# Transformer layer: latent attention, gated pooling, output projection, residual and layer norm

A Trainium2 kernel in Tile, and a series of changes to it. Each change is traced through the code, then its result is given.

Calls through `self.E` are recorded rather than issued: `note` derives dependencies from the tile regions that each call reads and writes, `schedule` gives each operation a start time and each tile a slot, and `issue` replays the calls in start order. Most matrix products run as three terms over a high and a low part of each operand and accumulate in PSUM. `out_projection` works on eight blocks of 128 rows, `z[0]` to `z[7]`, each with a `lo` and a `hi` half of 512 columns; it loads the residual input, scales it by `ALPHA` and adds or subtracts the products. `norm` then normalizes each block, with statistics either from `bn_stats` entries in `stats` or from ScalarE accumulators, keeps its scalars in eight columns of `small` chosen by `s % 4`, and stores the block to `out`.

## The inputs

The reference program's inputs, by name, type and shape:

~~~text
x: float32 [1, 1024, 1024]
positions: int32 [1, 1024]
w_in: float32 [1024, 2368]
q_norm_g: float32 [512]
w_uq: float32 [512, 768]
kv_norm_g: float32 [256]
w_ukv: float32 [256, 1024]
pool_w: float32 [4, 128, 128]
pool_scale: float32 [512]
w_out: float32 [1024, 1024]
ln_g: float32 [1, 1024]
ln_b: float32 [1, 1024]
~~~

## The kernel

This version passes the check below. Parts that the changes do not touch are left out, as marked.

~~~python
import heapq
from contextlib import ExitStack
from fractions import Fraction
import concourse.bass as bass
import concourse.tile as tile
from concourse import mybir
BF16 = mybir.dt.bfloat16
F32 = mybir.dt.float32
F32R = mybir.dt.float32r
I32 = mybir.dt.int32
AF = mybir.ActivationFunctionType
ALU = mybir.AluOpType
AX = mybir.AxisListType
P = 128
S = 1024
KD = 8
NH = 4
NB = S // P
SCALE = 192.0 ** -0.5
ALPHA = 2.0 ** 0.25
RMS_EPS = 1e-6
LN_EPS = 1e-5
NEG = -(2.0 ** 120)
PI = 3.14159265358979
WINDOWS = (2, 4, 8, 16)
N_BIG = 41
N_F32 = 13
LOADED = 18300.0
SCRATCH = 1024
UNIT_ORDER = (2, 3, 4, 0, 6, 5, 1, 7)
SIDE_AT = (9, 12, 16, 28, 20, 22, 25, 29)
WO_AT = (2, 3, 4, 5)
TAIL = (0, 320, 512, 768, 1024)
LAG = 3
PS_KINDS = {
    "a2": (0, (0, 1)), "a1": (0, (2, 3, 4, 5)),
    "x2": (1, (1,)), "x1": (1, (2, 3, 4, 5, 0)),
    "p2": (2, (0, 1)), "p1": (2, (2, 3, 4, 5)),
    "o1": (3, (2, 3, 4, 5, 0, 1)),
}
C_ID, C_ONE, C_INV, C_CNT, C_HALF, C_END = 0, 128, 256, 257, 272, 280
C_MASK, C_ALL = 280, 408
def two_pi_parts():
    digits = "3.14159265358979323846264338327950288419716939937510582097494459230781640628620899"
    pi = Fraction(digits.replace(".", "")) / 10 ** (len(digits) - 2)
    rest, parts = 1 / (2 * pi), []
    for _ in range(5):
        e = 0
        while rest * Fraction(2) ** e < 2 ** 11:
            e += 1
        part = Fraction(int(rest * Fraction(2) ** e)) / Fraction(2) ** e
        parts.append(float(part))
        rest -= part
    return parts
# ... lines 55 to 57 left out
class Issue:
    def __init__(self, plan, eng, real):
        self.plan, self.eng, self.real = plan, eng, real
    def __getattr__(self, method):
        def note(*args, **kw):
            self.plan.note(self.eng, method, getattr(self.real, method), args, kw)
        return note
class Planner:
    ENGINES = ("tensor", "vector", "scalar", "gpsimd", "sync")
    LAT = {
        ("tensor", "vector"): 200, ("tensor", "scalar"): 200, ("scalar", "vector"): 135, ("vector", "scalar"): 200,
        ("vector", "tensor"): 235, ("scalar", "tensor"): 270, ("gpsimd", "tensor"): 210,
    }
    def __init__(self, nc, tc, plan):
        self.tc, self.plan = tc, plan
        self.ops, self.access, self.pool_of, self.pools, self.avail = [], {}, {}, {}, {}
        self.preset, self.tracked, self.static = {}, set(), None
        for e in self.ENGINES:
            setattr(self, e, Issue(self, e, getattr(nc, e)))
    def tile(self, pool, kind, count, shape, dt):
        names = self.pools.setdefault(kind, (count, []))[1]
        k = len(names)
        if self.plan is None:
            tag = f"plan{shape[1]}" if kind in PS_KINDS else kind
            t = pool.tile(shape, dt, tag=tag, bufs=1, name=f"{kind}_{k}")
        elif kind in PS_KINDS:
            b = PS_KINDS[kind][1][self.plan["slot"][kind, k]]
            t = pool.tile([P, 2, 512] if b < 2 else [P, 512], dt, tag=f"place{b}", bufs=1, name=f"{kind}_{k}")
            if b < 2 and len(shape) == 2:
                t = t[:, 0, :]
        elif kind == "f":
            t = self.static[self.plan["slot"][kind, k]]
        else:
            t = pool.tile(shape, dt, tag=f"{kind}_{self.plan['slot'][kind, k]}", bufs=1, name=f"{kind}_{k}")
# ... lines 92 to 94 left out
    @staticmethod
    def cols(ap):
        n = 1
        for _, c in ap.ap[1:]:
            n *= c
        return n
    @staticmethod
    def region(ap):
        row = 1
        for d in ap.tensor.shape[1:]:
            row *= d
        if bass.MemoryType.PSUM in str(ap.space):
            return ap.tensor.name, 0, P, 0, row
        p0, c0 = divmod(ap.offset, row)
        return ap.tensor.name, p0, p0 + ap.ap[0][1], c0, c0 + 1 + sum((n - 1) * st for st, n in ap.ap[1:])
    def cost(self, eng, method, args, kw, reads, out):
        c = self.cols(out)
        psum = any(bass.MemoryType.PSUM in str(v.space) for v in reads + [out])
        if eng == "sync":
            return 630.0 if all("SB" in str(v.space) for v in reads + [out]) else 430.0
        if eng == "tensor":
            if method == "transpose":
                return 108.5
            dt = args[1].dtype
            if dt == F32:
                return max(4 * c / 2.4, 212.0)
            return (4 if dt == F32R and c < 256 else 1) * c / 2.4 + (13.5 if dt == F32R else 1)
        if eng == "vector":
            n = max([self.cols(v) for v in reads] + [c])
            if method == "memset":
                return 60 + n / 8
            if method in ("tensor_copy", "tensor_scalar") and not psum:
                return 66 + 0.58 * n
            return 69 + 1.0417 * n + (62 if method == "scalar_tensor_tensor" else 0)
        if eng == "scalar":
            return (51 if psum else 94) + 0.833 * c + (280 if "accum_out" in kw else 0)
        if method == "memset":
            return 142.0
        if method == "tensor_scalar":
            return 244 + 0.833 * c
        if method == "tensor_copy":
            return 100 + 3.4 * c
        if kw.get("op") == ALU.pow:
            return 264 + 200 * c
        return 148 + 2.105 * c
    def note(self, eng, method, fn, args, kw):
        o = Op()
        o.i, o.eng, o.call = len(self.ops), eng, (fn, args, kw)
        reads, writes = [], []
        for j, v in list(enumerate(args)) + list(kw.items()):
            if hasattr(v, "tensor") and hasattr(v, "offset"):
                (writes if j in ("out", "accum_out") or (j == 0 and "out" not in kw) else reads).append(v)
        o.cost = self.cost(eng, method, args, kw, reads, writes[0])
        o.move = 4 * self.cols(writes[0]) * writes[0].ap[0][1] / 332.0 if eng == "sync" else 0
        fun = args[2] if method == "activation" else None
        o.table = fun if fun in (AF.Silu, AF.Exp, AF.Sin) else None
        o.deps, o.tiles, o.from_ = set(), [], 0.0
        for v, wr in [(v, False) for v in reads] + [(v, True) for v in writes]:
            space = str(v.space)
            if "SB" not in space and bass.MemoryType.PSUM not in space and v.tensor.name not in self.tracked:
                continue
            name, p0, p1, c0, c1 = self.region(v)
            for a, b, t in self.avail.get(name, ()):
                if a < c1 and c0 < b:
                    o.from_ = max(o.from_, t)
            kept = []
            for a in self.access.get(name, []):
                j, q0, q1, d0, d1, w = a
                if q0 < p1 and p0 < q1 and d0 < c1 and c0 < d1 and j != o.i:
                    if wr or w or (bass.MemoryType.PSUM in space and self.ops[j].eng != eng):
                        o.deps.add(j)
                        if wr and p0 <= q0 and q1 <= p1 and c0 <= d0 and d1 <= c1:
                            continue
                kept.append(a)
            self.access[name] = kept + [(o.i, p0, p1, c0, c1, wr)]
            if name not in o.tiles:
                o.tiles.append(name)
        self.ops.append(o)
    def schedule(self, t0):
# ... lines 174 to 187 left out
        spare = {
            k: [(t0, q) for q in range(n) if k != "f" or q not in held]
            for k, (n, _) in self.pools.items() if k not in PS_KINDS
        }
        bank = [t0] * 6
        queue = {k: sorted((t for t in names if t in first), key=first.get) for k, (_, names) in self.pools.items()}
        slot = {t: q for t, (_, q) in self.preset.items()}
        free = dict.fromkeys(self.ENGINES, t0)
        waiting = {e: [o for o in ops if o.eng == e and not o.open] for e in self.ENGINES}
        dma_free, table = LOADED, None
        def fresh(o):
            return sorted((t for t in o.tiles if t in self.pool_of and t not in slot), key=first.get)
        def place(k):
            c = [(bank[b], q) for q, b in enumerate(PS_KINDS[k][1]) if bank[b] is not None]
            return min(c) if c else None
        def when(o):
            t = max(o.ready, free[o.eng])
            need = {}
            for x in fresh(o):
                need.setdefault(self.pool_of[x], []).append(x)
            for k, xs in need.items():
                if k in PS_KINDS and queue[k][:1] != xs:
                    return None
                if k in PS_KINDS:
                    stage = PS_KINDS[k][0]
                    if any(queue[j] for j in queue if j in PS_KINDS and PS_KINDS[j][0] < stage):
                        return None
                    p = place(k)
                    if p is None:
                        return None
                    t = max(t, p[0] + 100)
                    continue
                if len(spare[k]) < 1 + max(queue[k].index(x) for x in xs):
                    return None
                t = max(t, heapq.nsmallest(len(xs), spare[k])[-1][0] + 100)
            return t
        for _ in ops:
            best = None
            for e in self.ENGINES:
                c = [(t, o) for t, o in ((when(o), o) for o in waiting[e]) if t is not None]
                if c:
                    soon = min(t for t, _ in c)
# ... lines 230 to 232 left out
            t, o = best
            waiting[o.eng].remove(o)
            o.start, o.end = t, t + o.cost
            if o.table and o.table != table:
                table = o.table
                o.end += 1283
            free[o.eng] = o.end
            if o.move:
                dma_free = max(dma_free, t + 1600) + o.move
# ... lines 242 to 250 left out
            for x in o.tiles:
                if x in left:
                    left[x] -= 1
                    if not left[x] and self.pool_of[x] in PS_KINDS:
                        bank[PS_KINDS[self.pool_of[x]][1][slot[x]]] = o.end + 100
                    elif not left[x]:
                        heapq.heappush(spare[self.pool_of[x]], (o.end + 100, slot[x]))
            for q in follow[o.i]:
                if q.eng == o.eng and not o.move:
                    lat = 0 if o.eng == "tensor" else 60
                else:
                    lat = self.LAT.get((o.eng, q.eng), 205)
                q.ready = max(q.ready, o.end + lat)
                q.open -= 1
                if not q.open:
                    waiting[q.eng].append(q)
        return {
            "end": max(o.end for o in ops),
# ... lines 269 to 271 left out
    def issue(self):
        last = {}
        for _, o in sorted(zip(self.plan["start"], self.ops), key=lambda x: (x[0], x[1].i)):
            fn, args, kw = o.call
            ins = fn(*args, **kw).ins
            if o.eng in last:
                self.tc.add_manual_dep(
                    ins, last[o.eng],
                    mybir.DependencyInfo(mybir.DependencyClass.NoSync, mybir.DependencyReason.DATA),
                    reason="planned order",
                )
            last[o.eng] = ins.name
class Acc:
    def __init__(self, tiles):
        self.tiles = tiles
        if len(tiles) == 1:
            self.parts = [(tiles[0].rearrange("p a b -> p (a b)"), slice(0, 1024))]
        else:
            self.parts = [(tiles[0], slice(0, 512)), (tiles[1], slice(512, 1024))]
        self.banks = [(self.bank(n), slice(n * 512, n * 512 + 512)) for n in range(2)]
    def bank(self, n):
        return self.tiles[0][:, n, :] if len(self.tiles) == 1 else self.tiles[n]
class Layer:
    def __init__(self, ctx, tc, d, out, plans):
        self.tc, self.nc, self.d, self.out, self.plans = tc, tc.nc, d, out, plans
        c = ctx.enter_context(tc.tile_pool(name="const", bufs=1))
        man = ctx.enter_context(tc.tile_pool(name="man", bufs=1))
        self.cst = c.tile([P, C_END], F32, name="cst")
        self.prm = c.tile([P, 10], F32, name="prm")
        self.pp = c.tile([93, 2, 11], I32, name="pp")
        self.cmp = c.tile([93, 11], F32, name="cmp")
        self.viol = c.tile([93, 1], F32, name="viol")
        self.flag = c.tile([1, 1], I32, name="flag")
        self.warm = c.tile([P, 256], BF16, name="warm")
        self.one = c.tile([93, 1], F32, name="one")
        self.maskf = c.tile([P, 128], F32, name="maskf")
        self.small = c.tile([P, 96], F32, name="small")
        self.stats = c.tile([P, 36], F32, name="stats")
        self.ones_r = c.tile([P, 128], F32R, name="ones_r")
        self.r_parts = c.tile([P, 8], F32R, name="r_parts")
        self.lohi = c.tile([P, 2, 8], F32, name="lohi")
        self.m = [man.tile([P, S], F32, name=f"m{i}") for i in range(N_F32)]
        dram = ctx.enter_context(tc.tile_pool(name="spill", bufs=1, space=bass.MemoryType.DRAM))
        self.silu_d = [dram.tile([P, S], F32, name=f"silu_d{i}") for i in range(4)]
        self.trig_d = dram.tile([32, 2, S], F32, name="trig_d")
        self.wt_d = [dram.tile([P, 4 * 512], F32, name=f"wt_d{i}") for i in range(4)]
        self.yb_d = [dram.tile([P, S], F32, name=f"yb_d{i}") for i in range(4)]
# ... lines 319 to 324 left out
    def start(self):
# ... lines 326 to 335 left out
        nc.vector.memset(self.one, 1.0)
        nc.scalar.copy(self.stats[:1, 0:1], self.one[:1, :])
        nc.vector.tensor_tensor(out=self.cmp, in0=self.pp[:, 0, :], in1=self.pp[:, 1, :], op=ALU.is_ge)
        nc.vector.tensor_reduce(out=self.viol, in_=self.cmp, axis=AX.X, op=ALU.add)
        with self.tc.tile_pool(name="psf", bufs=1, space=bass.MemoryType.PSUM) as pf:
            wu = pf.tile([P, 256], F32, name="warmup")
            for _ in range(12):
                nc.tensor.matmul(wu, self.warm[:, 0:128], self.warm, start=True, stop=True)
            ps = pf.tile([1, 1], F32, name="psflag")
# ... lines 345 to 349 left out
    def w_first(self, k):
        return self.m[8 + k // 3][:, (k % 3) * 320 : (k % 3) * 320 + 320]
    def sub(self, o, a, b):
        self.E.vector.tensor_tensor(out=o, in0=a, in1=b, op=ALU.subtract)
    def mul(self, o, a, b):
        self.E.vector.tensor_tensor(out=o, in0=a, in1=b, op=ALU.mult)
    def add(self, o, a, b):
        self.E.vector.tensor_tensor(out=o, in0=a, in1=b, op=ALU.add)
    def low(self, lo, src, hi, pool=False):
        eng = self.E.gpsimd if pool else self.E.vector
        eng.tensor_tensor(out=lo, in0=src, in1=hi.bitcast(F32), op=ALU.subtract)
    def split(self, h, l, src, pool=False):
        self.E.scalar.copy(h, src)
        self.low(l, src, h, pool)
    def split_acc(self, h, l, acc):
        for f, c in acc.parts:
            self.E.scalar.copy(h[:, c], f)
            self.low(l[:, c], f, h[:, c])
    def T(self, dt=F32R):
        return self.E.tile(self.big, "b", N_BIG, [P, S], dt)
    def F(self):
        return self.E.tile(None if self.plans else self.big, "f", N_F32, [P, S], F32)
    def acc(self):
        if self.stage == 1:
            return Acc([self.E.tile(self.ps, "x2", 1, [P, 2, 512], F32)])
        self.n_acc += 1
        if self.n_acc % 2:
            return Acc([self.E.tile(self.ps, "ap"[self.stage // 2] + "2", 2, [P, 2, 512], F32)])
        return Acc([self.bank(), self.bank()])
    def bank(self):
        kind = ("a1", "x1", "p1", "o1")[self.stage]
        return self.E.tile(self.ps, kind, len(PS_KINDS[kind][1]), [P, 512], F32)
    def mm(self, acc, w, x, nk, wk):
        for k in range(nk):
            for s, (a, b) in enumerate(((w[0], x[0][k]), (w[0], x[1][k]), (w[1], x[0][k]))):
                for n in range(2):
                    self.E.tensor.matmul(
                        acc.bank(n), a[:, wk(k)], b[:, n * 512 : n * 512 + 512],
                        start=(k == 0 and s == 0), stop=(k == nk - 1 and s == 2),
                    )
    def run(self, ctx, full):
# ... lines 391 to 393 left out
        self.big = ctx.enter_context(tc.tile_pool(name=f"big_{tag}", bufs=1))
        self.ps = ctx.enter_context(tc.tile_pool(name=f"ps_{tag}", bufs=1, space=bass.MemoryType.PSUM))
# ... lines 396 to 420 left out
    PAIRS = (("a2", "a3"), ("u0", "g0"), ("u1", "g1"), ("u2", "g2"), ("u3", "g3"), ("q0", "q1"), ("q2", "q3"), ("kv0", "kv1"))
    W_IN = [n for p in PAIRS for n in p]
    def load(self, src):
        t = self.F()[:, : src.shape[1]]
        self.E.sync.dma_start(t, src)
        return t
    def load_split(self, src):
        raw, t = self.load(src), (self.T(), self.T())
        self.split(*t, raw)
        return t
    def load_pair(self, i):
        if i < len(self.PAIRS):
            self.raw[i] = [self.load(self.d["w_in"][self.W_IN.index(n)]) for n in self.PAIRS[i]]
# ... lines 434 to 458 left out
        def product(bank, a, b, first=True):
            for k in range(4):
                for s, (p, q) in enumerate(((0, 0), (0, 1), (1, 0))):
                    E.tensor.matmul(
                        bank, left[a][p][:, k * 128 : k * 128 + 128], right[b][k][q],
                        start=(first and k == 0 and s == 0), stop=(k == 3 and s == 2), skip_group_check=not first,
                    )
# ... lines 466 to 498 left out
        def put(name, j, raw):
            h, l = self.T(), self.T()
            self.split(h, l, raw)
            right.setdefault(name, []).extend((h[:, c], l[:, c]) for c in (lo, hi))
# ... lines 503 to 555 left out
            def mm(j, s, n):
                if j == 2:
                    a, x, last = narrow, s, 1
                else:
                    a, x, last = (wh, wh, wl)[s][:, j * 128 : j * 128 + 128], (0, 1, 0)[s], 2
                E.tensor.matmul(
                    accs[j].bank(n), a, self.xs[k][n][x],
                    start=(k == 0 and s == 0), stop=(k == KD - 1 and s == last),
                )
# ... lines 565 to 591 left out
    def tables(self):
        E = self.E
# ... lines 594 to 603 left out
        E.vector.tensor_copy(fr, posi)
        E.vector.tensor_scalar(out=ang, in0=fr, scalar1=self.inv, scalar2=None, op0=ALU.mult)
        E.vector.tensor_copy(ah, ang)
        self.low(al, ang, ah)
        first = True
        for c in INV_2PI:
            for a in (ah.bitcast(F32), al.bitcast(F32)):
                E.vector.tensor_scalar(out=ints, in0=a, scalar1=c, scalar2=None, op0=ALU.mult)
                E.vector.scalar_tensor_tensor(
                    out=turns if first else fr, in0=a, scalar=c, in1=ints, op0=ALU.mult, op1=ALU.subtract
                )
                if not first:
                    self.add(turns, turns, fr)
                first = False
# ... lines 618 to 624 left out
    def spread(self):
        E = self.E
        sc = self.sc.rearrange("p (a c) -> p a c", a=2)
        for c in range(4):
            E.sync.dma_start(self.trig_d[:, :, 256 * c : 256 * c + 256], sc[32 * c : 32 * c + 32])
        self.sin4, self.cos4 = self.F(), self.F()
        for i, t in enumerate((self.sin4, self.cos4)):
            E.sync.dma_start(t, self.trig_d[:, i, :].unsqueeze(0).to_broadcast([4, 32, S]))
    def rstd(self, squares, inv_n, dst, mult=None):
        E, tmp = self.E, self.small[:, 80:88]
        h, l, own = self.T(), self.T(), self.F()
# ... lines 636 to 648 left out
        E.vector.tensor_reduce(out=tmp, in_=own.rearrange("p (b c) -> p b c", c=128), axis=AX.X, op=ALU.add)
        E.vector.tensor_scalar(out=tmp, in0=tmp, scalar1=inv_n, scalar2=RMS_EPS, op0=ALU.mult, op1=ALU.add)
        E.gpsimd.tensor_tensor(out=dst, in0=tmp, in1=self.half, op=ALU.pow)
        if mult is not None:
            E.vector.tensor_scalar(out=dst, in0=dst, scalar1=mult, scalar2=None, op0=ALU.mult)
    def kv_norm_a(self):
        r_kv = self.small[:, 0:8]
        self.rstd(self.kv_sq, 1.0 / 256, r_kv)
# ... lines 657 to 660 left out
        for t, r in zip(self.diag, (r_h.bitcast(F32), r_l)):
# ... lines 662 to 665 left out
            )
    def kv_norm_b(self):
        E, acc = self.E, self.acc()
        for i, t in enumerate(self.diag):
# ... lines 670 to 674 left out
        for t in range(2):
            raw = self.kv_raw[t]
            for f, c in acc.parts:
                E.vector.scalar_tensor_tensor(
                    out=raw[:, c], in0=raw[:, c], scalar=self.prm[:, 4 + t : 5 + t], in1=f, op0=ALU.mult, op1=ALU.mult
                )
            h, l = self.T(), self.T()
# ... lines 682 to 697 left out
    def pool_window(self, g):
# ... lines 699 to 703 left out
        while step < w:
            o = bufs[i % 2]
            i += 1
            self.add(o[:, step:], cur[:, step:], cur[:, : S - step])
            E.gpsimd.tensor_copy(o[:, :step], cur[:, :step])
            cur, step = o, step * 2
        pl = self.F()
        E.vector.scalar_tensor_tensor(out=pl, in0=cur, scalar=1.0 / w, in1=u, op0=ALU.mult, op1=ALU.subtract)
        head = small[:, 16 : 16 + w - 1]
        self.mul(head, cur[:, : w - 1], self.cnt[:, : w - 1])
# ... lines 714 to 716 left out
    def pool_mix(self, g):
        acc = self.acc()
        h, l = self.pooled[g]
        self.mm(acc, self.wpool, ([h], [l]), 1, lambda k: slice(g * 128, g * 128 + 128))
        y = self.silu_b.pop(g)
        for f, c in acc.parts:
            self.E.vector.scalar_tensor_tensor(
                out=y[:, c], in0=f, scalar=self.prm[:, 6 + g : 7 + g], in1=y[:, c], op0=ALU.mult, op1=ALU.mult,
            )
        self.E.sync.dma_start(self.yb_d[g], y)
    def split_queries(self):
# ... lines 728 to 730 left out
        for j in range(4):
# ... lines 732 to 736 left out
            E.vector.scalar_tensor_tensor(
                out=l, in0=raw, scalar=g, in1=h.bitcast(F32), op0=ALU.mult, op1=ALU.subtract
            )
            E.scalar.activation(sq if j else self.q_sq, raw, AF.Square)
            if j:
                self.add(self.q_sq, sq, self.q_sq)
    def in_projection(self):
        E = self.E
# ... lines 745 to 781 left out
        self.stage = 2
    def up_projections(self):
        E = self.E
        w = {0: self.load_split(self.d["w_uq"][1])}
        self.q, self.k = [], []
        def uq(acc, w, j):
            o = (j % 2) * 512
            self.mm(acc, w, self.cq, 4, lambda k: slice(o + k * 128, o + k * 128 + 128))
        def head(h):
            acc = self.acc()
            uq(acc, w[h // 2], h)
            self.q.append((self.T(), self.T()))
            self.split_acc(*self.q[h], acc)
        w[1] = self.load_split(self.d["w_uq"][2])
        head(0)
        self.kv_norm_a()
        w_r = self.load_split(self.d["w_uq"][0])
        head(1)
        self.kv_norm_b()
        t1, t2 = self.acc(), self.acc()
        uq(t1, w_r, 0)
        uq(t2, w_r, 1)
        ra, rb, rc, rd = (self.F() for _ in range(4))
        cos4, sin4 = self.cos4, self.sin4
        for f, c in t1.parts:
            self.mul(ra[:, c], f, cos4[:, c])
            self.mul(rc[:, c], f, sin4[:, c])
        for f, c in t2.parts:
            self.mul(rb[:, c], f, sin4[:, c])
            self.mul(rd[:, c], f, cos4[:, c])
        self.sub(ra, ra, rb)
        self.add(rc, rc, rd)
        parts = []
        for r in (ra, rc):
            parts.append((self.T(), self.T()))
            self.split(*parts[-1], r)
        self.k_rope()
        w_uk = self.load_split(self.d["w_uk"])
# ... lines 820 to 839 left out
    def v_tile(self, t):
        E, acc = self.E, self.acc()
        w = self.w_uv
        for n in range(2):
            s0 = (2 * t + n) * 128
            for k in range(2):
                for s, (a, b) in enumerate(((0, 0), (0, 1), (1, 0))):
                    E.tensor.matmul(
                        acc.bank(n), self.ck[a][k][:, s0 : s0 + 128], w[b][:, k * 512 : k * 512 + 512],
                        start=(k == 0 and s == 0), stop=(k == 1 and s == 2),
                    )
        jobs = []
# ... lines 852 to 862 left out
    def attention(self):
# ... lines 864 to 870 left out
        if full:
# ... lines 872 to 875 left out
            pc = E.tile(self.big, "pc", 1, [P, 3, 8], I32)
# ... lines 877 to 881 left out
        def nblocks(i):
            return NB if full else i + 1
        def scores(t):
# ... lines 885 to 887 left out
            W = max(nk // chunks, 256)
            if chunks == 1:
                ps = self.bank().rearrange("p (a b) -> p a b", a=1)
            else:
                ps = E.tile(self.ps, "p2", 2, [P, 2, 512], F32)
# ... lines 893 to 900 left out
        def softmax(t):
# ... lines 902 to 904 left out
            if full:
# ... lines 906 to 908 left out
                E.vector.tensor_scalar(
                    out=bias, in0=bias, scalar1=self.lohi[:, 0, i : i + 1], scalar2=NEG, op0=ALU.is_gt, op1=ALU.mult
                )
                self.add(src, src, bias.rearrange("p (a b) -> p a b", a=2))
            if not full:
                w = nk // chunks
                diag = src[:, chunks - 1, w - 128 : w]
# ... lines 916 to 919 left out
            E.vector.tensor_scalar(
                out=nbias[:, c4], in0=nmax[:, c4], scalar1=self.r_q[:, i : i + 1], scalar2=None, op0=ALU.mult
            )
            pr = prs[t] = self.F()
# ... lines 924 to 927 left out
        def normalize(t):
            nk, c4, pr = state[t][2], slice(t % 4, t % 4 + 1), prs[t]
            E.vector.reciprocal(out=rinv[:, c4], in_=rsum[:, c4])
            E.gpsimd.tensor_scalar(
                out=pr[:, :nk], in0=pr[:, :nk], scalar1=rinv[:, c4], scalar2=1.0, op0=ALU.mult, op1=ALU.mult
            )
        def transposes(t):
# ... lines 935 to 939 left out
            for c in range((nb + 3) // 4):
# ... lines 941 to 945 left out
                for j in range(0, n, KT):
# ... lines 947 to 952 left out
                    lows.append((lv, ps[:, j : j + w, :], hv))
            if not full and q == 2:
                for x in self.pt_tile(pt, (h, g, 2 * g + 1)):
                    E.gpsimd.memset(x[:, 512 + 256 : 512 + 384].bitcast(F32), 0.0)
            return lows
        def pv(h, g):
# ... lines 959 to 961 left out
            for j in range(nb):
# ... lines 963 to 966 left out
                for s, (a, b) in enumerate(((vh, ph_), (vl, ph_), (vh, pl_))):
                    E.tensor.matmul(
                        ps[:, q0:], a[:, v0], b[:, k0], start=(j == 0 and s == 0), stop=(j == nb - 1 and s == 2)
                    )
            if self.ya[h] is None:
# ... lines 972 to 980 left out
        side = {}
        if not full:
            side = {}
            for t, job in zip(SIDE_AT, [(self.yb_split, g) for g in range(4)] + [(self.wo_first, k) for k in range(4)]):
                side.setdefault(t, []).append(job)
        N = len(units)
# ... lines 987 to 996 left out
        for t in range(2, N + lag + 1):
# ... lines 998 to 1010 left out
            if 0 <= t - lag < N:
                h, i = units[t - lag]
                seen.add((h, i))
                if all((h, i // GQ * GQ + q) in seen for q in range(GQ)):
                    pend.append((h, i // GQ))
            while full and pend:
                pv(*pend.pop(0))
            for job, a in side.get(t, []):
# ... lines 1019 to 1025 left out
    def pt_tile(self, pt, key):
        if key not in pt:
            pt[key] = (self.T(), self.T())
        return pt[key]
    @staticmethod
    def blocks(t, odd):
        return t.rearrange("p (q t c) -> p t q c", t=2, c=128)[:, odd]
    def out_sums(self, k):
        lo, hi = slice(0, 512), slice(512, 1024)
        a, b = self.load(self.d["w_out"][k]), self.load(self.d["w_out"][k + 4])
        r, s = self.F(), self.F()
        self.sub(r[:, lo], a[:, hi], a[:, lo])
        self.sub(r[:, hi], b[:, hi], r[:, lo])
        self.sub(s[:, lo], b[:, hi], a[:, hi])
        self.sub(s[:, hi], r[:, hi], b[:, lo])
        self.E.sync.dma_start(self.wt_d[k][:, 0:1024], r)
        self.E.sync.dma_start(self.wt_d[k][:, 1024:2048], s)
    def yb_split(self, g, pool=False):
        y = self.load(self.yb_d[g])
        h, l = self.T(), self.T()
        self.split(h, l, y, pool)
        for i, name in enumerate(("a12", "a22")):
            self.left[name, g] = (self.blocks(h, i), self.blocks(l, i))
# ... lines 1049 to 1066 left out
    def wo_first(self, k, pool=False):
        self.right_part(k, ("b21", "t4"), self.F(), True)
    def left_sums(self, h):
# ... lines 1070 to 1083 left out
        self.sub(s4, a12, r2)
        self.split(*views[1][3])
        for i, v in enumerate(views):
            for j in range(2):
                self.left[f"s{2 * i + j + 1}", h] = (v[1][j], v[2][j])
    def product(self, bank, a, b, p, first=True, cols=slice(0, 512)):
        for k in range(4):
            for s, (i, j) in enumerate(((0, 0), (0, 1), (1, 0))):
                self.E.tensor.matmul(
                    bank, self.left[a, k][i][:, p, :], self.right[b, k][j][:, cols],
                    start=(first and k == 0 and s == 0), stop=(k == 3 and s == 2), skip_group_check=not first,
                )
    def bn(self, s, i, c):
        self.E.vector.bn_stats(out=self.stats_of(s)[:, 6 * i : 6 * i + 6], in_=self.z[s][:, c])
    def stats_of(self, s):
        return self.stats[:, 0:18] if s % 2 else self.stats[:, 18:36]
    def norm(self, s, n, how="vector"):
        E, small, ln_g, ln_b = self.E, self.small, self.ln_g, self.ln_b
        z = self.z.pop(s)
        b0 = 48 + 8 * (s % 4)
        mv, rs, neg = small[:, b0 : b0 + 2], small[:, b0 + 2 : b0 + 3], small[:, b0 + 3 : b0 + 4]
        if n:
            E.vector.bn_aggr(out=mv, in_=self.stats_of(s)[:, : 6 * n])
            E.vector.tensor_scalar(out=rs, in0=mv[:, 1:2], scalar1=LN_EPS, scalar2=None, op0=ALU.add)
        else:
            t, total = self.T(F32), small[:, b0 + 4 : b0 + 6]
            E.scalar.activation(t, z, AF.Identity, accum_out=total[:, 0:1])
            E.vector.tensor_scalar(out=neg, in0=total[:, 0:1], scalar1=-1.0 / 1024, scalar2=None, op0=ALU.mult)
            if how == "vector":
                E.vector.tensor_scalar(
                    out=mv[:, 0:1], in0=total[:, 0:1], scalar1=1.0 / 1024, scalar2=None, op0=ALU.mult
                )
            E.scalar.activation(t, z, AF.Square, bias=neg, accum_out=total[:, 1:2])
            E.vector.tensor_scalar(
                out=rs, in0=total[:, 1:2], scalar1=1.0 / 1024, scalar2=LN_EPS, op0=ALU.mult, op1=ALU.add
            )
        E.gpsimd.tensor_tensor(out=rs, in0=rs, in1=self.half[:, 0:1], op=ALU.pow)
        if how == "gpsimd":
            E.vector.tensor_scalar(out=neg, in0=neg, scalar1=rs, scalar2=None, op0=ALU.mult)
            for c in (slice(0, 512), slice(512, 1024)):
                E.scalar.activation(z[:, c], z[:, c], AF.Identity, bias=neg, scale=rs)
                E.gpsimd.tensor_tensor(out=z[:, c], in0=z[:, c], in1=ln_g[:, c], op=ALU.mult)
                E.gpsimd.tensor_tensor(out=z[:, c], in0=z[:, c], in1=ln_b[:, c], op=ALU.add)
                E.sync.dma_start(self.out[s * 128 : s * 128 + 128, c], z[:, c])
            return
        def center(c):
            E.vector.scalar_tensor_tensor(
                out=z[:, c], in0=z[:, c], scalar=mv[:, 0:1], in1=ln_g[:, c], op0=ALU.subtract, op1=ALU.mult
            )
        def scale(c, pool=False):
            if pool:
                E.scalar.activation(z[:, c], z[:, c], AF.Identity, scale=rs)
                E.gpsimd.tensor_tensor(out=z[:, c], in0=z[:, c], in1=ln_b[:, c], op=ALU.add)
            else:
                E.vector.scalar_tensor_tensor(
                    out=z[:, c], in0=z[:, c], scalar=rs, in1=ln_b[:, c], op0=ALU.mult, op1=ALU.add
                )
            E.sync.dma_start(self.out[s * 128 : s * 128 + 128, c], z[:, c])
        if how == "vector":
            center(slice(0, 1024))
            scale(slice(0, 1024))
            return
        cs = [slice(a, b) for a, b in zip(TAIL, TAIL[1:])]
        center(cs[0])
        scale(cs[0], True)
        center(cs[1])
        for c, c_next in zip(cs[1:], cs[2:] + [None]):
            scale(c)
            if c_next:
                center(c_next)
    def out_projection(self):
        E = self.E
        lo, hi = slice(0, 512), slice(512, 1024)
        self.ln_g, self.ln_b = self.F(), self.F()
        self.z = {}
        def residual(s, c, f, op):
            z = self.z[s][:, c]
            E.vector.scalar_tensor_tensor(out=z, in0=z, scalar=ALPHA, in1=f, op0=ALU.mult, op1=op)
        for k in range(4):
            self.right_part(k, ("b11", "t2"), self.T(F32))
        for a, b, odd, op in (("a12", "b21", 0, ALU.add), ("a22", "t4", 1, ALU.subtract)):
            for p in (0, 2):
                ps = E.tile(self.ps, "p2", 2, [P, 2, 512], F32)
                for q in (p, p + 1):
                    s = 2 * q + odd
                    self.z[s] = self.load(self.d["x"][s * 128 : s * 128 + 128, :])
                    self.product(ps[:, q - p, :], a, b, q)
                    residual(s, lo, ps[:, q - p, :], op)
        self.stage = 3
        x = []
        for p in range(4):
            x.append(self.bank())
            self.product(x[p], "a11", "b11", p)
            self.add(self.z[2 * p][:, lo], x[p], self.z[2 * p][:, lo])
        for h in range(NH):
            self.left_sums(h)
        for names in (("t1", "t3"), ("b22",)):
            for k in range(4):
                self.right_part(k, names, self.T(F32))
        E.sync.dma_start(self.ln_g, self.d["ln"][0:1, :].partition_broadcast(128))
        E.sync.dma_start(self.ln_b, self.d["ln"][1:2, :].partition_broadcast(128))
        y = {}
        for p in range(4):
            e, o = 2 * p, 2 * p + 1
            self.product(x[p], "s2", "t2", p, False)
            residual(e, hi, x[p], ALU.add)
            cs = [slice(0, 512)] if p < 3 else [slice(0, 256), slice(256, 512)]
            y[p] = [(self.bank()[:, : c.stop - c.start], c) for c in cs]
            for f, c in y[p]:
                self.product(f, "s1", "t1", p, True, c)
                residual(o, slice(512 + c.start, 512 + c.stop), f, ALU.add)
            self.product(x[p], "s3", "t3", p, False)
            for i, c in enumerate((lo, hi)):
                self.add(self.z[o][:, c], x[p], self.z[o][:, c])
                if p > 1:
                    self.bn(o, i, c)
            if p < 2:
                self.norm(o, 0, "gpsimd")
                self.last(p, y[p])
                self.norm(e, 0, "vector" if p else "gpsimd")
            elif p == 2:
                self.norm(5, 2)
        self.bn(6, 0, lo)
        self.norm(7, 2)
        self.last(2, y[2])
        for i, (f, c) in enumerate(y[3]):
            self.last(3, [(f, c)])
            self.bn(6, i + 1, slice(512 + c.start, 512 + c.stop))
        self.norm(4, 0)
        self.norm(6, 3, "tail")
    def last(self, p, parts):
        for f, c in parts:
            self.product(f, "s4", "b22", p, False, c)
            z = self.z[2 * p][:, 512 + c.start : 512 + c.stop]
            self.add(z, f, z)
def plan(parts, full):
    tc, d, out = parts
    tc.__enter__()
    layer = Layer(ExitStack(), tc, d, out, None)
    layer.run(ExitStack(), full)
    return layer.plan
def program(tc, d, out, build, mode="both"):
    plans = {full: plan(build(), full) for full in (False, True) if mode == "both" or full == (mode == "full")}
    with ExitStack() as ctx:
# ... lines 1228 to 1239 left out
def constants():
    import jax.numpy as jnp
    import numpy as np
    c = np.zeros((P, C_ALL), np.float32)
    c[:, C_ID : C_ID + 128] = np.eye(P)
    c[:, C_ONE : C_ONE + 128] = 1.0
    freq = np.asarray(10000.0 ** (-jnp.arange(32, dtype=jnp.float32) / 32))
    c[:, C_INV] = np.tile(freq, 4)
    c[:, C_CNT : C_CNT + 15] = 1.0 / np.arange(1, 16)
    c[:, C_HALF : C_HALF + 8] = -0.5
    c[:, C_MASK : C_MASK + 128] = np.where(np.arange(P)[:, None] >= np.arange(P)[None, :], 0.0, NEG)
    return c
def layouts(inp):
    import numpy as np
    A = {k: np.asarray(v) for k, v in inp.items()}
    C = np.ascontiguousarray
# ... lines 1256 to 1258 left out
    def blocks(w, k):
        return w.reshape(k, P, -1).transpose(1, 0, 2).reshape(P, -1)
# ... lines 1261 to 1289 left out
def kernel(**inputs):
# ... lines 1291 to 1295 left out
    def build():
        nc = _bacc.Bacc("TRN2", target_bir_lowering=False, num_devices=1, dynamic_dma_scratch_size=SCRATCH)
        d = {
            k: nc.dram_tensor(k, v.shape, _mybir.dt.from_np(v.dtype), kind="ExternalInput").ap()
            for k, v in arrays.items()
        }
        out = nc.dram_tensor("out", (S, 1024), F32, kind="ExternalOutput").ap()
        return _tile.TileContext(nc), d, out
# ... lines 1304 to 1309 left out
~~~

## The check

Each version is built for the chip and then run in the instruction-level simulator with its race detector on. The run must end, and the outputs must be finite and agree with the reference within bounds. A version can fail by a data race (a PSUM bank conflict among them), a semaphore race, a deadlock, NaN or inf, wrong values, a read of memory that it has not written, or a refusal by the build. The simulator fills memory that was never written with NaN and refuses most reads of bytes that still belong to an earlier tile. Tile gives a tile its slot at its first write; tiles of one tag take their slots in the order in which the code first writes them, while other ready work may be reordered; a deadlock over slots is found when the kernel is built.

## Change 1, to the kernel above

~~~diff
--- before.py
+++ after.py
@@ -1096,7 +1096,7 @@
     def bn(self, s, i, c):
         self.E.vector.bn_stats(out=self.stats_of(s)[:, 6 * i : 6 * i + 6], in_=self.z[s][:, c])
     def stats_of(self, s):
-        return self.stats[:, 0:18] if s % 2 else self.stats[:, 18:36]
+        return self.stats[:, 18 * (s // 2 % 2) : 18 * (s // 2 % 2) + 18]
     def norm(self, s, n, how="vector"):
         E, small, ln_g, ln_b = self.E, self.small, self.ln_g, self.ln_b
         z = self.z.pop(s)
~~~

The change makes `stats_of` choose between the two halves of `self.stats` by the parity of `s // 2` instead of the parity of `s`. Two things are to be checked: whether the entries that `bn` wrote for block 7 are intact when `bn_aggr` in `norm(7, 2)` reads them, and whether those of block 5 are intact when `norm(5, 2)` reads them.

Blocks 6 and 7 both have `s // 2` equal to 3, so both now use `stats[:, 18:36]`; block 5 has 2 and uses `stats[:, 0:18]`. In pass `p = 3`, `self.bn(o, i, c)` with `o = 7` writes columns 18 to 23 for `lo` and 24 to 29 for `hi`. After the loop `self.bn(6, 0, lo)` writes columns 18 to 23 again, and only then does `self.norm(7, 2)` let `bn_aggr` read columns 18 to 29. `note` sees these overlapping regions in that order, so the overwrite follows block 7's entry and the read follows the overwrite. `bn_aggr` combines the `lo` half of block 6 with the `hi` half of block 7.

For block 5, columns 0 to 11 are written in pass `p = 2` and `norm(5, 2)` is called in the same pass. Blocks 6 and 7 write only from column 18 on, and block 4 takes the `n == 0` branch. Block 5 is intact, while `center` and `scale` apply a mean and deviation of mixed rows to block 7, rows 896 to 1023.

Verdict: it gives wrong values.

Result: the version gave wrong values.

~~~text
output 0 (1, 1024, 1024): relative error 2.269e-02 (under 2e-2 is asked for); farthest at (0, 904, 518): -3.178597927093506 for -3.7592225074768066
~~~

## Change 2, to the kernel above

~~~diff
--- before.py
+++ after.py
@@ -1096,7 +1096,7 @@
     def bn(self, s, i, c):
         self.E.vector.bn_stats(out=self.stats_of(s)[:, 6 * i : 6 * i + 6], in_=self.z[s][:, c])
     def stats_of(self, s):
-        return self.stats[:, 0:18] if s % 2 else self.stats[:, 18:36]
+        return self.stats[:, 18 * (s // 2 % 2) : 18 * (s // 2 % 2) + 18]
     def norm(self, s, n, how="vector"):
         E, small, ln_g, ln_b = self.E, self.small, self.ln_g, self.ln_b
         z = self.z.pop(s)
@@ -1109,10 +1109,6 @@
             t, total = self.T(F32), small[:, b0 + 4 : b0 + 6]
             E.scalar.activation(t, z, AF.Identity, accum_out=total[:, 0:1])
             E.vector.tensor_scalar(out=neg, in0=total[:, 0:1], scalar1=-1.0 / 1024, scalar2=None, op0=ALU.mult)
-            if how == "vector":
-                E.vector.tensor_scalar(
-                    out=mv[:, 0:1], in0=total[:, 0:1], scalar1=1.0 / 1024, scalar2=None, op0=ALU.mult
-                )
             E.scalar.activation(t, z, AF.Square, bias=neg, accum_out=total[:, 1:2])
             E.vector.tensor_scalar(
                 out=rs, in0=total[:, 1:2], scalar1=1.0 / 1024, scalar2=LN_EPS, op0=ALU.mult, op1=ALU.add
@@ -1200,16 +1196,18 @@
             if p < 2:
                 self.norm(o, 0, "gpsimd")
                 self.last(p, y[p])
-                self.norm(e, 0, "vector" if p else "gpsimd")
+                self.norm(e, 0, "gpsimd")
             elif p == 2:
                 self.norm(5, 2)
+        self.bn(4, 0, lo)
+        self.last(2, y[2])
+        self.bn(4, 1, hi)
+        self.norm(7, 2)
+        self.norm(4, 2)
         self.bn(6, 0, lo)
-        self.norm(7, 2)
-        self.last(2, y[2])
         for i, (f, c) in enumerate(y[3]):
             self.last(3, [(f, c)])
             self.bn(6, i + 1, slice(512 + c.start, 512 + c.stop))
-        self.norm(4, 0)
         self.norm(6, 3, "tail")
     def last(self, p, parts):
         for f, c in parts:
~~~

The change selects the `stats` half by `s // 2`, drops the mean write to `mv` from the `n == 0` branch, moves block 2 to the "gpsimd" path and block 4 to `bn_stats`, and reorders the tail. Two things are to be checked: whether each `stats` half is read by its `norm` before another block overwrites it, and whether every `norm` that reads `mv[:, 0:1]` has written it.

Blocks 4 and 5 share `stats[:, 0:18]`; blocks 6 and 7 share `stats[:, 18:36]`. Block 5 writes columns 0 to 11 in pass `p = 2`, and `norm(5, 2)` reads them there, before `self.bn(4, 0, lo)` rewrites columns 0 to 5. `bn(4, 1, hi)` follows `last(2, y[2])`, which completes that half, and `norm(4, 2)` reads both entries. Block 7 fills columns 18 to 29 in pass `p = 3`; `norm(7, 2)` now stands before `self.bn(6, 0, lo)`. `note` records each later write over an earlier read as a dependency, so the planned order keeps every entry until its `bn_aggr`.

Only `center` reads `mv[:, 0:1]`. The calls with `n` of 0 are blocks 1, 0, 3 and 2, all with "gpsimd"; that path normalizes with `bias=neg, scale=rs` and returns above `center`. Blocks 5, 7 and 4 pass 2 and block 6 passes 3, so `bn_aggr` writes `mv` before `center` in each. All eight blocks are normalized and stored from their own statistics.

Verdict: it passes the check.

Result: the version passed the check.

## Change 3, on top of change 2

~~~diff
--- before.py
+++ after.py
@@ -1196,15 +1196,12 @@
             if p < 2:
                 self.norm(o, 0, "gpsimd")
                 self.last(p, y[p])
-                self.norm(e, 0, "gpsimd")
+                self.norm(e, 0, "vector" if p else "gpsimd")
             elif p == 2:
                 self.norm(5, 2)
-        self.bn(4, 0, lo)
+        self.bn(6, 0, lo)
+        self.norm(7, 2)
         self.last(2, y[2])
-        self.bn(4, 1, hi)
-        self.norm(7, 2)
-        self.norm(4, 2)
-        self.bn(6, 0, lo)
         for i, (f, c) in enumerate(y[3]):
             self.last(3, [(f, c)])
             self.bn(6, i + 1, slice(512 + c.start, 512 + c.stop))
~~~

The change returns block 2 to the "vector" path, puts `bn(6, 0, lo)` ahead of `norm(7, 2)`, and removes the two `bn` calls and the `norm` call for block 4. Two things are to be checked: whether `mv[:, 0:1]` is written before `center` reads it in `norm(2, 0, "vector")`, and whether all eight row blocks of `out` are normalized and stored.

For `p = 1` the call is `norm(2, 0, "vector")`, with `b0 = 48 + 8 * (2 % 4) = 64`: `mv` is `small[:, 64:66]`, `rs` column 66, `neg` column 67, `total` columns 68 and 69. With `n` of 0, `bn_aggr` is not called, and the version it starts from has no mean write in this branch; of its columns of `small` it fills `total`, `neg` and `rs` only. `center(slice(0, 1024))` then takes `scalar=mv[:, 0:1]`, column 64. Block 6 shares these columns, but its `bn_aggr` comes later in the code and must wait for that read. No printed line writes column 64 earlier, so `center` reads memory that was never written, and the simulator refuses the read; a chip would subtract whatever stood there.

Two further faults lie behind this one and would show only when outputs are compared. Without a `norm` call for block 4, rows 512 to 639 of `out` are never stored. `self.bn(6, 0, lo)` also overwrites columns 18 to 23 of `stats` before `norm(7, 2)` reads block 7's entry. The refused read stops the run first.

Verdict: it reads memory that it has not written, or goes out of bounds.

Result: the version read memory that it had not written, or went out of bounds.

~~~text
RuntimeError: Attempt to read data for sbuf tensor small_70 (id: 15) accessed memory that's uninitialized
~~~
